# A change to a kernel

A Trainium2 kernel in raw Bass. Each change is traced through the code before it is run; then its result is given, and at the end why.

## The inputs

From the reference program:

~~~python
D_MODEL = 1024
BATCH = 1
SEQ = 256
DEPTH = 2
N_MEM = 256
RMS_EPS = 1e-6
MAX_POS_OFFSET = 1024
MASK_VALUE = -1e30
SSM_GROUPS = 32
SSM_GROUP_CH = 16
SSM_WIDTH = SSM_GROUPS * SSM_GROUP_CH
SSM_STATE = 64
MLA_HEADS = 8
MLA_Q_RANK = 512
MLA_KV_RANK = 256
MLA_NOPE = 64
MLA_ROPE = 32
MLA_V = 64
MLA_WIDTH = MLA_HEADS * MLA_V
ROPE_THETA = 10000.0
Q_BLOCK = 128
HG_HEADS = 4
HG_DK = 128
HG_DV = 128
HG_WIDTH = HG_HEADS * HG_DK
HG_CHUNK = 64
X_HEADS = 4
X_HEAD_DIM = 128
X_WIDTH = X_HEADS * X_HEAD_DIM
D_FF = -(-(8 * D_MODEL) // (3 * 256)) * 256
N_BRANCH = 3
IN_SPLITS = [SSM_WIDTH, MLA_Q_RANK, MLA_KV_RANK, MLA_ROPE,
             HG_HEADS * HG_DK, HG_HEADS * HG_DK, HG_HEADS * HG_DV, HG_HEADS * HG_DV,
             N_BRANCH * D_MODEL]
D_IN = sum(IN_SPLITS)
HEAD_DIM = 64
A_HEADS = 8
A_KV = 1
A_WINDOW = 128
A_QBLOCK = 128
B_HEADS = 8
B_KV = 2
CMP_LEN = 32
CMP_STRIDE = 16
CMP_HIDDEN = 256
SLC_LEN = 64
SLC_TOPN = 8
WIN_LEN = 512
B_QBLOCK = 128
C_HEADS = 16
def setup_inputs(seed=0):
    out = dict(first_inputs(seed))
    for name, value in second_inputs(seed + 1).items():
        if name != "x":
            out[name + "_2"] = value
    return out
def setup_inputs(seed=0):
    import zlib
    import numpy as np
    out = dict(_drawn_inputs(seed))
    spreads = {}
    factors = {'ssm_lam_re': 64.0,
     'ssm_lam_im': 3.712,
     'ssm_b_re': 5.275,
     'ssm_b_im': 5.169,
     'ssm_c_re': 5.256,
     'ssm_c_im': 5.194,
     'ssm_log_step': 3.943,
     'mla_q_norm': 8.0,
     'mla_kv_norm': 4.61,
     'norm_cross': 7.441,
     'norm_mem': 4.862,
     'b_ada_2': 8.0,
     'norm_g_2': 8.0,
     'a_sinks_2': 22.211,
     'cmp_pe_k_2': 8.0,
     'cmp_w1_k_2': 5.437,
     'cmp_w2_k_2': 5.116,
     'cmp_pe_v_2': 8.0,
     'final_g_2': 7.38}
    for name, (base, spread) in spreads.items():
        noise = np.random.default_rng([zlib.crc32(name.encode()), seed]).standard_normal(out[name].shape)
        drawn = base * np.exp(spread * noise) if base else spread * noise
        out[name] = __import__('jax').numpy.asarray(drawn.astype(out[name].dtype))
    for name, factor in factors.items():
        out[name] = (out[name] * factor).astype(out[name].dtype)
    return out
~~~

## The kernel

This version passes the check below. Parts that the changes do not touch are left out, as marked.

~~~python
from contextlib import ExitStack
import math
import numpy as np
import concourse.bass as bass
from concourse import mybir
F32 = mybir.dt.float32
I32 = mybir.dt.int32
U8 = mybir.dt.uint8
ALU = mybir.AluOpType
ACT = mybir.ActivationFunctionType
AXX = mybir.AxisListType.X
P = 128
S = 256
# ... lines 14 to 43 left out
HD = 64
# ... lines 45 to 49 left out
def shape_constants():
# ... lines 51 to 57 left out
    parts["steps"] = np.broadcast_to(np.arange(S), (P, S))
    parts["freq"] = np.broadcast_to((10000.0 ** (-(np.arange(P) % 16).astype(np.float32) / 16.0))[:, None], (P, 1))
# ... lines 60 to 73 left out
    parts["cos2"] = np.cos(ang)
    parts["sin2"] = np.sin(ang)
# ... lines 76 to 98 left out
class Jobs:
    def __init__(self, names, work_done, work_free, bank, first=0):
        self.at = {n: first + i for i, n in enumerate(names)}
# ... lines 102 to 127 left out
class Ring:
    def __init__(self, pieces, landed, done, ring):
        self.pieces, self.landed, self.done, self.ring = pieces, landed, done, ring
        self.at = {p[0]: i for i, p in enumerate(pieces)}
        assert len(self.at) == len(pieces)
    def load(self, sp, before):
        for n, (key, src, kt, cols, last_job, _) in enumerate(self.pieces):
# ... lines 135 to 169 left out
class Attention:
# ... lines 171 to 179 left out
    def pe(self, nc, pe, i):
# ... lines 181 to 199 left out
        if 0 <= i - LAG - 1 < len(self.u):
# ... lines 201 to 210 left out
            for s, v in enumerate(vs):
# ... lines 212 to 217 left out
    def act(self, nc, act, i):
        if i < len(self.u):
# ... lines 220 to 224 left out
            for t in range(TT):
                n = u["keys"][t]
                ins = nc.scalar.activation(self.probs[:, i % PROBS, t, 0:n], b[:, t * S:t * S + n], ACT.Exp,
                                           bias=self.stat(i, 1)[:, t:t + 1], scale=u["scale"],
# ... lines 229 to 240 left out
    def dve(self, nc, dve, link, i):
        if i < len(self.u):
# ... lines 243 to 248 left out
            scaled = u["scale"] == 1.0
# ... lines 250 to 258 left out
            if not scaled:
                link(ins)
                ins = nc.vector.tensor_scalar(self.stat(i, 1), most, -u["scale"], None, ALU.mult)
# ... lines 262 to 287 left out
PAIR_LAG = 2
class PairAttention:
    def __init__(self, units, jobs, ojobs, sems, psum, scratch, stats, ident, base=0):
# ... lines 291 to 294 left out
        self.steps = len(units) + PAIR_LAG + 1
# ... lines 296 to 298 left out
    def row(self, i, h, t, n):
        at = 768 * (i % (PAIR_LAG + 1)) + (128 * h if t == 0 else 256 + 256 * h)
# ... lines 301 to 311 left out
    def pe(self, nc, pe, i):
        if i < len(self.u):
# ... lines 314 to 317 left out
            for at, (q, k) in enumerate(u["parts"]):
# ... lines 319 to 325 left out
        if 0 <= i - PAIR_LAG < len(self.u):
            j = i - PAIR_LAG
# ... lines 328 to 340 left out
        if 0 <= i - PAIR_LAG - 1 < len(self.u):
            j = i - PAIR_LAG - 1
# ... lines 343 to 351 left out
            for s, v in enumerate(vs):
# ... lines 353 to 358 left out
    def act(self, nc, act, i):
# ... lines 360 to 373 left out
        if 0 <= i - PAIR_LAG < len(self.u):
            j = i - PAIR_LAG
# ... lines 376 to 383 left out
    def dve(self, nc, dve, link, i):
# ... lines 385 to 431 left out
        if 0 <= i - PAIR_LAG - 1 < len(self.u):
            u = self.u[i - PAIR_LAG - 1]
# ... lines 434 to 437 left out
def pair_masks(const):
    return [(lambda b: b.rearrange("p h (a k) -> p h a k", k=P)[:, :, 0:4:3, :],
             const("causal").unsqueeze(1).unsqueeze(1).broadcast_to([P, 2, 2, P]))]
def pair_jobs(units, fill=None):
    names = []
    for i in range(len(units) + PAIR_LAG + 1):
        if i < len(units):
            names += [f"{units[i]} scores {n}" for n in range(2)]
        if 0 <= i - PAIR_LAG < len(units):
            u = units[i - PAIR_LAG]
            names += [f"{u} turned {s}" for s in range(1 if u.endswith("cmp") else 2)]
        names += [x for x in (fill or {}).get(i, []) if not x.startswith(("silu", "part"))]
    return names
def tensor_helpers(nc, pe, jobs, ojobs, ring, m):
    ones, ident = m["const"]("ones"), m["const"]("ident")
# ... lines 453 to 461 left out
    def sum_squares_after(name, source, squares, before, summed, nth, outputs, between=None):
# ... lines 463 to 474 left out
    def transposed(name, pieces, c0, src, kt, widths=(P, P), ready=None, tile_ready=None,
# ... lines 476 to 481 left out
        for n, width in enumerate(widths):
# ... lines 483 to 491 left out
    def natural(name, pieces, src, kt, tiles, c0=0, width=512):
        b = jobs.begin(pe, name)
        w = [ring.arrived(pe, p) for p in pieces]
        for n, t in enumerate(tiles):
# ... lines 496 to 532 left out
def approximate_root(nc, dst, src, n, eps):
    return nc.scalar.activation(dst, src, ACT.Abs_reciprocal_sqrt, scale=1.0 / n, bias=eps)
def refine_root(V, link, total, r, t, n):
    link(V.scalar_tensor_tensor(out=t, in0=r, scalar=-0.5 / n, in1=r, op0=ALU.mult, op1=ALU.mult))
    link(V.scalar_tensor_tensor(out=t, in0=total, scalar=n * EPS, in1=t, op0=ALU.add, op1=ALU.mult))
    return V.scalar_tensor_tensor(out=r, in0=t, scalar=1.5, in1=r, op0=ALU.add, op1=ALU.mult)
# ... lines 539 to 545 left out
def causal_masks(const):
    return [(lambda b: b.rearrange("p (a k) -> p a k", k=P)[:, 0:4:3, :],
             const("causal").unsqueeze(1).broadcast_to([P, 2, P]))]
def attention_jobs(units, fill=None):
    names = []
    for i in range(len(units) + LAG + 1):
# ... lines 552 to 555 left out
        names += [x for x in (fill or {}).get(i, []) if not x.startswith(("silu", "part"))]
# ... lines 557 to 579 left out
def layer_plan(layer, before):
# ... lines 581 to 586 left out
    for n, m in enumerate(HG_STEPS):
# ... lines 588 to 600 left out
    names += ["mq rope", "mq0", "mq1", "krope swap", "mq swap", "mk0", "mk1", "mv0", "mv1"]
# ... lines 602 to 611 left out
def layer_o_plan(layer):
    names = ["square latents", "hg out 0", "hg out 1", "ssm out 0", "ssm out 1"] + [f"mla heads{c}" for c in range(4)]
    names += ["square xc", "mem heads0", "mem heads1", "square xf"]
# ... lines 615 to 620 left out
    def wide(key, w, c0, cols, last, of=layer):
        for h in range(2):
            piece(f"{key}.{h}", w, 4 * h, 4, c0, cols, last, of)
# ... lines 624 to 689 left out
def load_raw(eng, layer, a, m, raw_in):
    flag, braw, craw = m["flag"], m["braw"], m["craw"]
# ... lines 692 to 694 left out
    param(braw[:, 0], a["ssm_b_re"][layer].rearrange("(j g) p h -> (g p) j h", g=2))
    param(braw[:, 1], a["ssm_b_im"][layer].rearrange("(j g) p h -> (g p) j h", g=2))
    param(craw[:, 0], a["ssm_c_re"][layer].rearrange("(i g) h p -> (g h) i p", g=8))
    param(craw[:, 1], a["ssm_c_im"][layer].rearrange("(i g) h p -> (g h) i p", g=8))
def first_block_layer(nc, block, layer, a, m, sems, books):
# ... lines 700 to 707 left out
    const, ident, ones = m["const"], m["const"]("ident"), m["const"]("ones")
# ... lines 709 to 753 left out
    bT, cT, braw, craw, rows, srows = (m[n] for n in ("bT", "cT", "braw", "craw", "rows", "srows"))
# ... lines 755 to 760 left out
    step, log_r, turns, mod, absturns, rad, sin_, cos_ = (small(i) for i in range(8))
# ... lines 762 to 790 left out
    for c in range(MLA_H // 2):
# ... lines 792 to 794 left out
        mla_units.append(dict(
# ... lines 796 to 800 left out
            masks=pair_masks(const),
# ... lines 802 to 805 left out
    for h in range(X_H):
        mem_units.append(dict(
            name=X_UNITS[h], keys=(S, S), scale=1.0 / math.sqrt(128), halves=2,
# ... lines 809 to 819 left out
    def _(pe):
# ... lines 821 to 880 left out
        for n, part in enumerate(("re", "im")):
# ... lines 882 to 886 left out
        for n, part in enumerate(("re", "im")):
# ... lines 888 to 917 left out
        for n, level in enumerate(HG_STEPS):
# ... lines 919 to 974 left out
        def ssm_out(i):
# ... lines 976 to 978 left out
            for nth, (w, by, part) in enumerate(((0, 0, 0), (2, 1, 1), (1, 1, 0), (1, 0, 1))):
# ... lines 980 to 997 left out
        def queries(name, tiles, width, heads, c0):
            b = jobs.begin(pe, name)
            for i, tile in enumerate(tiles):
# ... lines 1001 to 1008 left out
        def swap16(name, x, width, after):
            b = jobs.begin(pe, name)
            jobs.evacuated(pe, after)
            close(nc.tensor.matmul(b[:, 0:width], const("swap16"), x, start=True, stop=True))
        pe.wait_ge(sig["latents_normed"], 6)
        queries("mq rope", (0, 1), ROPE, 4, NOPE)
# ... lines 1015 to 1017 left out
        swap16("mq swap", qR, 2 * S, "mq rope")
# ... lines 1019 to 1121 left out
        for u in range(FF_STEPS + DOWN_STEPS):
            down = u >= FF_STEPS
            for job, made in PRODUCTS.items():
                b = jobs.begin(pe, f"{job}{u}")
                for i, p in enumerate(made):
# ... lines 1127 to 1143 left out
    def _(act):
# ... lines 1145 to 1155 left out
        def copy(name, dst, width=2 * S, rows_=P, func=ACT.Copy, scale=1.0):
# ... lines 1157 to 1159 left out
            jobs.release(nc.scalar.activation(dst, b, func, scale=scale), name)
# ... lines 1161 to 1173 left out
        nc.scalar.activation(sin_, turns, ACT.Sin, scale=TWO_PI)
        nc.scalar.activation(cos_, absturns, ACT.Sin, scale=-TWO_PI, bias=m["halfpi"]).then_inc(sig["lam_ready"], 1)
# ... lines 1176 to 1178 left out
        def angles(n):
# ... lines 1180 to 1185 left out
            for i in range(4):
                th = turns[:, 4 * n + i:4 * n + i + 1]
                nc.scalar.activation(t[:, 1, i, :], const("steps"), ACT.Copy, scale=th)
                ins = nc.scalar.activation(t[:, 0, i, :], const("steps"), ACT.Identity, scale=th, bias=m["round"])
            ins.then_inc(sig["angles"], 1)
        def tables(n):
# ... lines 1192 to 1194 left out
            nc.scalar.activation(t[:, 0], t[:, 0], ACT.Sin, scale=-TWO_PI, bias=m["halfpi"])
            nc.scalar.activation(t[:, 1], t[:, 1], ACT.Sin, scale=-TWO_PI).then_inc(sig["tables"], 1)
# ... lines 1197 to 1227 left out
        jobs.release(nc.scalar.activation(cT[:, 2], b, ACT.Copy, scale=-1.0), "cT re")
# ... lines 1229 to 1241 left out
        for n in range(len(HG_STEPS)):
# ... lines 1243 to 1251 left out
            if n == 4:
                tables(0)
                if layer == 0:
                    act.wait_ge(sig["rope_angles"], 1)
                    link(nc.scalar.activation(m["rope_sin"][:, :], turning, ACT.Sin))
                    nc.scalar.activation(m["rope_cos"][:, :], whole_turn, ACT.Sin, scale=-1.0,
# ... lines 1258 to 1286 left out
        copy("mq rope", qR, scale=1.0 / math.sqrt(QK))
        for n in range(2):
            copy(f"mq{n}", qN[:, 2 * n:2 * n + 2, :], scale=1.0 / math.sqrt(QK))
# ... lines 1290 to 1327 left out
        def tail_squares(c):
# ... lines 1329 to 1333 left out
            if layer:
                act.wait_ge(next_sig["par_ready"], 1)
                for k in (2 * c, 2 * c + 1):
                    ins = nc.scalar.activation(gained_square(k), xT[:, k, :], ACT.Square, scale=nfinal(k))
# ... lines 1338 to 1351 left out
    def _(pool):
# ... lines 1353 to 1355 left out
        nc.gpsimd.tensor_copy(srows.rearrange("j (g p) -> j g p", g=2),
                              m["steps_in"].unsqueeze(2).broadcast_to([NPAIR, 2, 64])).then_inc(sig["steps_spread"], 1)
# ... lines 1358 to 1364 left out
        for c, sign in enumerate((1.0, -1.0)):
            for g, half in enumerate(("even", "odd")):
                dst = Cm[c].rearrange("p (i g n) -> p i g n", i=4, g=2)[:, :, g, :]
                ins = nc.gpsimd.tensor_scalar(dst, craw[:, c], const(half), sign, ALU.mult, ALU.mult)
# ... lines 1369 to 1375 left out
    def _(dve):
        link = Chain(dve, dve_step)
        V = nc.vector
# ... lines 1379 to 1418 left out
        def rope_angles():
# ... lines 1420 to 1424 left out
            link(V.tensor_scalar(ang, pos, const("freq"), None, ALU.mult))
# ... lines 1426 to 1444 left out
        link(V.scalar_tensor_tensor(out=turns, in0=lim, scalar=1.0 / TWO_PI, in1=step, op0=ALU.mult, op1=ALU.mult))
        link(V.tensor_scalar(mod, turns, ROUND, ROUND, ALU.add, ALU.subtract))
        link(V.tensor_tensor(turns, turns, mod, ALU.subtract))
        V.scalar_tensor_tensor(out=absturns, in0=turns, scalar=-1.0, in1=turns, op0=ALU.mult,
# ... lines 1449 to 1468 left out
        cb = [c.unsqueeze(2).broadcast_to([P, NPAIR, 16]) for c in (cre, cim)]
        V.tensor_tensor(tb[0], braw[:, 0], cb[0], ALU.mult)
        V.tensor_tensor(tb[1], braw[:, 1], cb[1], ALU.mult)
        V.tensor_tensor(tb[2], braw[:, 1], cb[0], ALU.mult)
        link(V.tensor_tensor(tb[3], braw[:, 0], cb[1], ALU.mult))
        for c, op in enumerate((ALU.subtract, ALU.add)):
# ... lines 1475 to 1494 left out
        if layer == 0:
# ... lines 1496 to 1500 left out
            link(V.tensor_tensor(memT, memT, rstd[:, S:2 * S].unsqueeze(1).broadcast_to([P, KT, S]), ALU.mult))
# ... lines 1502 to 1521 left out
        def exponents(n):
            level = HG_STEPS[n]
            e = E[n % 2]
            if level == "128":
                c4 = cum.rearrange("p (h c) n -> p h c n", c=4)
                e4 = e.rearrange("p (h c n) -> p h c n", h=HG_H, c=4)
                end = [c4[:, :, c, CHUNK:CHUNK + 1].broadcast_to([P, HG_H, CHUNK]) for c in range(4)]
# ... lines 1529 to 1533 left out
                V.tensor_tensor(e4[:, :, 0, :], tot.unsqueeze(2).broadcast_to([P, HG_H, CHUNK]), run[0],
# ... lines 1535 to 1537 left out
            if mm == CHUNK:
                c2 = cum.rearrange("p (n two) c -> p n two c", two=2)
                key, qry = c2[:, :, 0, 1:CHUNK + 1], c2[:, :, 1, 1:CHUNK + 1]
                mid_k = c2[:, :, 0, CHUNK:CHUNK + 1].broadcast_to([P, 8, CHUNK])
                mid_q = c2[:, :, 1, 0:1].broadcast_to([P, 8, CHUNK])
                e3 = e.rearrange("p (n two c) -> p n two c", two=2, c=CHUNK)
                dk, dq = e3[:, :, 0, :], e3[:, :, 1, :]
            else:
# ... lines 1546 to 1548 left out
                mid = v[:, :, :, 0, mm - 1:mm].broadcast_to([P, 16, blocks, mm])
# ... lines 1550 to 1564 left out
        def gather(n):
# ... lines 1566 to 1571 left out
            mask = m["levels"][:, li * P:(li + 1) * P].unsqueeze(1).broadcast_to([P, HG_H, P])
            for t, dst in enumerate((A0[:, :, 0:P], A1)):
# ... lines 1574 to 1614 left out
        def scan(p):
            j = 2 * p
            tb = tab[(p // 2) % 2]
            cos_b, sin_b = (tb[:, c, j % 4:j % 4 + 2, :].unsqueeze(2).broadcast_to([P, 2, 2, S]) for c in range(2))
# ... lines 1619 to 1629 left out
            for i in range(2):
                r = rad[:, j + i:j + i + 1].broadcast_to([P, S])
# ... lines 1632 to 1658 left out
        def rope(name, x):
            n = x.shape[1]
            b = jobs.full(dve, name)[:, 0:n * S].rearrange("p (n t) -> p n t", t=S)
            cs, sn = (m[c][:, :].unsqueeze(1).broadcast_to([P, n, S]) for c in ("rope_cos", "rope_sin"))
            sw = swapped[:, 0:n * S].rearrange("p (n t) -> p n t", t=S)
            V.tensor_tensor(sw, b, sn, ALU.mult)
            jobs.release(V.tensor_tensor(x, x, cs, ALU.mult), name)
            jobs.evacuated(dve, name)
            link(V.tensor_tensor(x, x, sw, ALU.add))
        if layer == 0:
            dve.wait_ge(sig["rope_tables"], 1)
        rope("krope swap", krope.unsqueeze(1))
        rope("mq swap", qR)
# ... lines 1672 to 1693 left out
        def residual(prefix, before=None):
# ... lines 1695 to 1734 left out
        def mix_tokens():
            t = [[hT[:, 4 * half:4 * half + 4, n * P:(n + 1) * P] for n in range(2)] for half in range(2)]
            dve.wait_ge(sig["normed"], 3 * KT)
            for i, (x, y) in enumerate(((t[0][1], t[0][0]), (t[1][1], mixed[0]), (t[1][1], t[0][1]),
# ... lines 1739 to 1788 left out
            link(V.tensor_tensor(ffT[:, 2 * u:2 * u + 2, :].rearrange("p m (n t) -> p m n t", n=2), whole[:, 0],
                                 whole[:, 1], ALU.mult))
            dve.sem_inc(sig["ff_ready"], 1)
            if u in (4, 8):
                mix_down_tokens(u // 4 - 1, range(4))
            if u < 3:
                ada_store(V, dve, link, m, ojobs, *ADA_GAP[layer][u])
        mix_down_tokens(2, (1, 2, 3))
        for u in range(FF_STEPS, FF_STEPS + DOWN_STEPS):
            mix_down(u, (3,))
            c = 2 * (u - FF_STEPS)
            x = [[xT[:, c + m_, n * P:(n + 1) * P] for n in range(2)] for m_ in range(2)]
            def add(to, what):
                return V.tensor_tensor(to, to, what, ALU.add)
            dve.wait_ge(sig["parts_copied"], u + 1)
            b = jobs.full(dve, f"a{u}")
            link(add(x[0][0], one[:, 0:P]))
            jobs.release(add(x[0][0], b[:, S:S + P]), f"a{u}")
            b = jobs.full(dve, f"b{u}")
            link(V.tensor_tensor(two[:, 0:P], one[:, 0:P], b[:, 0:P], ALU.add))
            jobs.release(V.tensor_tensor(four[:, 0:P], two[:, 0:P], b[:, S:S + P], ALU.add), f"b{u}")
            if u + 1 < FF_STEPS + DOWN_STEPS:
                mix_down(u + 1, (0, 1))
            jobs.evacuated(dve, f"b{u}")
            add(x[0][1], four[:, 0:P])
            link(add(x[1][1], four[:, 0:P]))
            link(add(x[1][0], two[:, 0:P]))
            b = jobs.full(dve, f"c{u}")
            add(x[1][1], b[:, 0:P])
            link(add(x[1][0], b[:, 0:P]))
            jobs.release(add(x[1][0], b[:, S:S + P]), f"c{u}")
            if u + 1 < FF_STEPS + DOWN_STEPS:
                mix_down(u + 1, (2,))
            if u == FF_STEPS + 1:
                if layer == 0:
                    params("next params", m["par"][1], next_sig["par_ready"])
                    norm_memory(later_mem, 1, next_sig["mem_normed"])
                else:
                    b = jobs.full(dve, "next params")
                    jobs.release(V.tensor_copy(m["par2"][:, 0:NROWS2], b[:, 0:NROWS2]), "next params")
                    jobs.evacuated(dve, "next params")
                    dve.sem_inc(next_sig["par_ready"], 1)
            if u == FF_STEPS + DOWN_STEPS - 1:
                add_squares(V, dve, link, next_sig["squares"], next_sig["summed"], lambda c: hT[:, 2 * c:2 * c + 2, :], 0)
                if layer:
                    add_squares(V, dve, link, next_sig["gained"], next_sig["gained_summed"], m["gained_pair"], 0)
            b = jobs.full(dve, f"d{u}")
            jobs.release(add(x[0][1], b[:, 0:P]), f"d{u}")
            for job in "acd":
                jobs.evacuated(dve, f"{job}{u}")
            dve.sem_inc(sig["down_added"], 1)
A_UNITS = [f"a{c}" for c in range(4)]
B_UNITS = [f"b{c} {branch}" for c in range(4) for branch in ("slc", "win", "cmp")]
AB_UNITS = A_UNITS + B_UNITS
C_UNITS = [f"c{c}" for c in range(8)]
AB_FILL = {0: ["kvc"], 1: ["ks", "vs"], 2: ["k swap0", "kw swap", "qb0"], 3: ["qb swap0", "hidden k"],
# ... lines 1845 to 1856 stand in the diff
SECOND_O += [f"b heads{c}" for c in range(3)] + ["ada13 turned", "b heads3", "square 2"]
SECOND_O += [f"ada1{n} turned" for n in (4, 5)] + [f"c heads{c}" for c in range(8)] + ["square 3"]
ROWS2 = {}
for _name, _n in (("nfinal", 8), ("ng0", 8), ("ng1", 8), ("final", 8), ("pe_k", 16), ("pe_v", 16)):
    ROWS2[_name] = (sum(n for _, n in ROWS2.values()), _n)
NROWS2 = sum(n for _, n in ROWS2.values())
def second_plan():
    names = ["ada10", "square 0", "square 1", "ada11", "ada12", "qa0", "qa1", "ka", "va", "qa swap0", "qa swap1", "ka swap"]
    names += ["kw", "vw"] + pair_jobs(AB_UNITS, AB_FILL)
    names += [f"even out{c}" for c in range(4)]
    names += ["ada14", "ada15", ] + ODD_FIRST
    names += pair_jobs(C_UNITS, C_FILL)
    names += [f"odd out{c}" for c in range(4)] + [f"final{n}" for n in range(4)]
    return names
def second_pieces(a):
    out = []
    def piece(key, w, k0, kt, c0, cols, last, of=0):
        source = [w[of, k0 * P:(k0 + kt) * P, c0:c0 + cols].rearrange("(k p) n -> p k n", p=P)]
        out.append((key, source, kt, cols, last, 1))
    def wide(key, w, c0, cols, last, of=0):
        for h in range(2):
            piece(f"{key}.{h}", w, 4 * h, 4, c0, cols, last, of)
    def ada(n):
        wide(f"ada1{n}", a["w_ada_2"], 512 * n, 512, f"ada1{n}", 1)
    for n in range(3):
        ada(n)
    w = a["w_in_even_2"]
    wide("qa", w, E_QA, 512, "qa1")
    wide("kva", w, E_KA, 128, "va")
    wide("kvwg", w, E_KW, 280, "vw")
    wide("kvcs", w, E_KC, 512, "vs")
    wide("qb", w, E_QB, 512, "qb1")
    for x in "kv":
        for n in range(2):
            piece(f"w1{x}.{n}", a[f"cmp_w1_{x}_2"], 8 * n, 8, 0, CMP_H, f"hidden {x}")
    wide("zb", w, E_ZB, 512, "zb3")
    wide("za", w, E_ZA, 512, "za3")
    ada(3)
    for n in range(2):
        wide(f"even out{n}", a["w_out_even_2"], 512 * n, 512, f"even out{2 * n + 1}")
    for n in (4, 5):
        ada(n)
    w = a["w_in_odd_2"]
    def seven(key, w, c0):
        for h in range(2):
            piece(f"{key}.{h}", w, 4 * h, 4, c0, 512, f"{key.upper()} {'cd'[h]}")
# ... lines 1903 to 1911 stand in the diff
        wide(f"odd out{n}", a["w_out_odd_2"], 512 * n, 512, f"odd out{2 * n + 1}")
    return out
NPARAM2 = len(ROWS2)
def load_second_params(eng, a, m, param_in):
    rows = m["rows2"]
    def param(dst, src):
        eng.dma_start(dst, src).then_inc(param_in, 16)
    def row(name, src):
        at, n = ROWS2[name]
        param(rows[at:at + n, :], src)
    vec = "(a p) -> a p"
    row("nfinal", a["norm_final"].rearrange(vec, p=P))
    row("ng0", a["norm_g_2"][0].rearrange(vec, p=P))
    row("ng1", a["norm_g_2"][1].rearrange(vec, p=P))
    row("final", a["final_g_2"].rearrange(vec, p=P))
    row("pe_k", a["cmp_pe_k_2"][0].rearrange("(m l) d -> m (l d)", l=2))
    row("pe_v", a["cmp_pe_v_2"][0].rearrange("(m l) d -> m (l d)", l=2))
def second_block(nc, block, a, m, sems, books, out):
    shared = sems["shared"]
    dve_step, act_step = shared["dve_step"], shared["act_step"]
    negmax_ready, rows_ready = shared["negmax_ready"], shared["rows_ready"]
    sig = sems["named"][DEPTH]
    psum = m["psum"]
    jobs, ojobs, ring = books[DEPTH]
    ojobs_before = books[DEPTH - 1][1]
    const, ident, ones = m["const"], m["const"]("ident"), m["const"]("ones")
    xT, hT, par, rstd, rows, ada = m["xT"], m["hT"], m["par2"], m["rstd"], m["rows2"], m["ada"]
    G, QKr, SCR = m["G"], m["QK"], m["SCR"]
    probs, turned = m["probs"], m["turned"]
    qa, qb, z = m["ql"], m["uT"], m["memT"]
    sq = QKr[:, 2048:4096].rearrange("p (k t) -> p k t", t=S)
    gained_sq = QKr[:, 0:2048].rearrange("p (k t) -> p k t", t=S)
    swapped = SCR[:, 0:512].rearrange("p (n t) -> p n t", t=S)
    second_sum = m["newton"][:, S:2 * S]
    raw = QKr[:, 0:1024].rearrange("p (n t) -> p n t", t=S)
    vc = QKr[:, 1024:1280]
    kS = G[:, 0:512].rearrange("p (g t) -> p g t", t=S)
    kW = G[:, 512:1024].rearrange("p (g t) -> p g t", t=S)
    kA = G[:, 1024:1280]
    vS = G[:, 1280:1792].rearrange("p (t g n) -> p t g n", t=TT, g=2)
    vW = G[:, 1792:2304].rearrange("p (t g n) -> p t g n", t=TT, g=2)
    vA = G[:, 2304:2560].rearrange("p (t n) -> p t n", t=TT)
    gl = G[:, 2560:2608].rearrange("p (t n) -> p t n", t=TT)
    KK = [G[:, 2624 + 512 * i:3136 + 512 * i].rearrange("p (g t) -> p g t", t=S) for i in range(2)]
    U = [G[:, 3648 + 480 * i:4128 + 480 * i].rearrange("p (m g c) -> p m g c", m=16, g=2) for i in range(2)]
    hid = [G[:, 4608 + 60 * i:4668 + 60 * i].rearrange("p (h n) -> p h n", h=2) for i in range(2)]
    w2 = [G[:, 4736 + 256 * i:4992 + 256 * i].rearrange("p (h n) -> p h n", h=2) for i in range(2)]
    kC = G[:, 5248:5278]
    vC = G[0:CMP_N, 5280:5536].rearrange("p (g n) -> p g n", g=2)
    sinks = G[:, 5536:5544]
    minus_sinks = G[:, 5544:5552]
    hidden = [G[0:2 * CMP_N, 5552 + 256 * i:5808 + 256 * i] for i in range(2)]
    gs, both = m["small"][:, 0:16], m["small"][:, 16:24]
    qO = QKr[:, 0:2048].rearrange("p (k t) -> p k t", t=S)
    kO = QKr[:, 2048:4096].rearrange("p (k t) -> p k t", t=S)
# ... lines 1967 to 1979 left out
    c_out = G[:, 2048:3584].rearrange("p (k t) -> p k t", t=S)
# ... lines 1981 to 1984 left out
    causal = pair_masks(const)
    scale = HD ** -0.5
# ... lines 1987 to 2002 left out
    a_units = [unit(A_UNITS[c], c, qa, kA, causal + [(lambda b: b[:, :, S:S + P],
                                                      const("window").unsqueeze(1).broadcast_to([P, 2, P]))],
                    [vA[:, s, :] for s in range(TT)], (f"a heads{c}", True, True), raw_store(a_out, c),
                    wait=roped(1, "va"), sink=lambda h, c=c: sinks[:, 2 * c + h:2 * c + h + 1],
                    floor=minus_sinks[:, 2 * c:2 * c + 2].unsqueeze(2).broadcast_to([P, 2, TT])) for c in range(4)]
    b_units = []
    cmpmask = const("cmpmask").rearrange("p (t n) -> p t n", t=TT).unsqueeze(1).broadcast_to([P, 2, TT, CMP_N])
    for c in range(4):
        g = c // 2
        for i, (k, v) in enumerate(((kS[:, g, :], [vS[:, s, g, :] for s in range(TT)]),
# ... lines 2013 to 2021 left out
    c_units = [unit(C_UNITS[c], c, qO, kO[:, c, :], causal, [vO[:, s, c * P:(c + 1) * P] for s in range(TT)],
                    (f"c heads{c}", True, True), raw_store(c_out, c) if c in RAW else stored(0, c),
                    wait=roped(5 + c // 2),
                    v_wait=lambda pe, c=c: pe.wait_ge(sig["seven_made"], SEVENS.index(f"V{c // 4}") + 1))
# ... lines 2026 to 2041 left out
    def _(pe):
# ... lines 2043 to 2046 left out
        def wide(key):
            return [f"{key}.0", f"{key}.1"]
        def swap(name, src, width, after, rows_=P):
# ... lines 2050 to 2052 left out
            close(nc.tensor.matmul(b[:, 0:width], const("swap32"), src, start=True, stop=True))
# ... lines 2054 to 2102 left out
        def out_part(prefix, c, tiles, tile_done):
# ... lines 2104 to 2108 left out
            for n, c0 in enumerate(pair(c)):
# ... lines 2110 to 2116 left out
        def even_tile(k):
            pe.wait_ge(sig["gated"], 1) if k < 4 else ojobs.evacuated(pe, f"b heads{k - 4}")
        def odd_tile(k):
            if k in RAW:
                pe.wait_ge(sig["gated"], 3 if k >= 4 else 2)
            else:
                ojobs.evacuated(pe, f"c heads{k}")
        def ab_fill(i):
            for name in AB_FILL.get(i, []):
                n = int(name[-1]) if name[-1].isdigit() else None
                if name.startswith("silu"):
# ... lines 2128 to 2164 left out
        def last_output(prefix, name, before, nth, between=None):
# ... lines 2166 to 2170 left out
        def seven_job(name):
# ... lines 2172 to 2174 left out
            u = SEVENS.index(key)
            for i, p in enumerate(PRODUCTS[job]):
# ... lines 2177 to 2203 left out
        def odd_job(name):
# ... lines 2205 to 2208 left out
            if "swap" in name:
                x, t = (qO, "q") if name[0] == "q" else (kO, "k")
                if f"{t}{n}" in jobs.at:
                    jobs.evacuated(pe, f"{t}{n}")
                else:
                    pe.wait_ge(sig["seven_made"], SEVENS.index(f"{t.upper()}{n // 2}") + 1)
# ... lines 2215 to 2222 left out
        for i in range(att_c.steps):
            att_c.pe(nc, pe, i)
            for name in C_FILL.get(i, []):
                if name.startswith("part"):
                    out_part("odd", int(name[-1]), range(4), odd_tile)
                elif not name.startswith("silu"):
# ... lines 2229 to 2239 left out
    def _(act):
        link = Chain(act, act_step)
        def copy(name, dst, c0=0, width=2 * S, rows_=P, func=ACT.Copy, last=True, scale=1.0):
# ... lines 2243 to 2245 left out
            ins = nc.scalar.activation(dst, b, func, scale=scale)
# ... lines 2247 to 2268 left out
        for n in range(2):
            copy(f"qa{n}", qa[:, 2 * n:2 * n + 2, :], scale=scale)
# ... lines 2271 to 2286 left out
        def silu(x):
            at, names = SILU[x]
            if isinstance(names, str):
                act.wait_ge(sig["seven_made"], SEVENS.index(names) + 1)
# ... lines 2291 to 2293 left out
            nc.scalar.activation(z[:, at:at + 4, :], z[:, at:at + 4, :], ACT.Silu).then_inc(sig["silu"], 1)
        def ab_fill(i):
            for name in AB_FILL.get(i, []):
# ... lines 2297 to 2299 left out
                if name.startswith("silu"):
                    silu(name[-1])
# ... lines 2302 to 2310 left out
                elif name.startswith("qb"):
                    copy(name, qb[:, 2 * n:2 * n + 2, :], scale=scale)
# ... lines 2313 to 2329 left out
        def odd_copy(name):
            if name[0].isupper():
                key, job = name.split()
                u = SEVENS.index(key)
                if job == "a":
                    b = jobs.full(act, name)
                    if u:
                        jobs.evacuated(act, f"{SEVENS[u - 1]} b")
# ... lines 2338 to 2340 left out
            if name[0] == "q":
                copy(name, qO[:, 2 * n:2 * n + 2, :], scale=scale)
# ... lines 2343 to 2347 left out
        for i in range(att_c.steps):
            att_c.act(nc, act, i)
            for name in C_FILL.get(i, []):
                if name.startswith("silu"):
                    silu(name[-1])
                elif "swap" not in name and not name.startswith("part"):
                    odd_copy(name)
        square(3)
        for n in range(4):
            copy(f"final{n}", o_nat[:, n // 2, 512 * (n % 2):512 * (n % 2) + 512])
    @block.vector
    def _(dve):
        link = Chain(dve, dve_step)
        V = nc.vector
        def gains(n):
            link(V.tensor_scalar(gs[:, 8 * n:8 * n + 8], ada[:, 24 * n + 8:24 * n + 16], 1.0, None, ALU.add))
            link(V.tensor_tensor(gs[:, 8 * n:8 * n + 8], gs[:, 8 * n:8 * n + 8], col(f"ng{n}", 0, 8), ALU.mult))
        gains(0)
        link(V.tensor_tensor(both, gs[:, 0:8], col("nfinal", 0, 8), ALU.mult))
        def scaled(gain, dst, signal, r, after=None):
            for k in range(KT):
                ins = V.scalar_tensor_tensor(out=dst[:, k, :], in0=xT[:, k, :], scalar=gain(k), in1=r,
                                             op0=ALU.mult, op1=ALU.mult)
                ins.then_inc(signal, 1)
                if after and k:
                    after(k - 1)
            if after:
                after(KT - 1)
        def refined(n, book):
            b = book.full(dve, f"square {n}")
            dve.wait_ge(sig["root"], n + 1)
            book.release(refine_root(V, link, b[:, 0:S], rstd[:, 0:S], m["newton"][:, 0:S], D), f"square {n}")
            book.evacuated(dve, f"square {n}")
        def modulated(layer, r, gains):
            def shifted(k):
                shift = ada[:, 24 * layer + k:24 * layer + k + 1]
                dve.wait_ge(sig["scaled"], KT * layer + k + 1)
                V.tensor_scalar(hT[:, k, :], hT[:, k, :], shift, None, ALU.add).then_inc(sig["normed"], 1)
            scaled(lambda k: gains[:, k:k + 1], hT, sig["scaled"], r, shifted)
        def residual(prefix, layer, before):
            for c in range(4):
                if c == 3:
                    add_squares(V, dve, link, sig["squares"], sig["summed"], lambda c: sq[:, 2 * c:2 * c + 2, :], before)
                b = jobs.full(dve, f"{prefix}{c}")
                for i in range(2):
                    k = 2 * c + i
                    ins = V.scalar_tensor_tensor(out=xT[:, k, :], in0=b[:, i * S:(i + 1) * S],
                                                 scalar=ada[:, 24 * layer + 16 + k:24 * layer + 17 + k],
                                                 in1=xT[:, k, :], op0=ALU.mult, op1=ALU.add)
                jobs.release(ins, f"{prefix}{c}")
            jobs.evacuated(dve, f"{prefix}3")
        refined(0, jobs)
        r2 = m["newton"][:, 0:S]
        link(V.tensor_tensor(r2, rstd[:, 0:S], rstd[:, 0:S], ALU.mult))
        b = jobs.full(dve, "square 1")
        jobs.release(V.tensor_tensor(second_sum, b[:, 0:S], r2, ALU.mult), "square 1")
        jobs.evacuated(dve, "square 1")
        V.memset(raw[64:P, 3, :], 0.0).then_inc(sig["small_ready"], 1)
        dve.sem_inc(sig["second_sum"], 1)
        dve.wait_ge(sig["root"], 2)
        link(refine_root(V, link, second_sum, rstd[:, S:2 * S], r2, D))
# ... lines 2409 to 2418 stand in the diff
            jobs.evacuated(dve, name)
            link(V.tensor_tensor(x, x, sw, ALU.add))
        def both_halves(dst, src):
            for half in range(2):
                at = slice(64 * half, 64 * half + 64)
                for g in range(2):
                    ins = V.tensor_copy(dst[at, g, :], src[64 * g:64 * g + 64, :])
            link(ins)
        def roped():
            dve.sem_inc(sig["rope_done"], 1)
        def windows(n):
            jobs.evacuated(dve, "kvc")
            src = (raw[:, 0, :], vc)[n]
            for g in range(2):
                V.tensor_copy(KK[n][0:64, g, :], src[64 * g:64 * g + 64, :])
                ins = V.tensor_copy(KK[n][64:P, g, 0:S - 1], src[64 * g:64 * g + 64, 1:S])
            link(V.memset(KK[n][64:P, :, S - 1:S], 0.0))
            v = KK[n].rearrange("p g (c m two) -> p m g c two", m=8, two=2)
            for mh in range(2):
                pe_ = col("pe_k" if n == 0 else "pe_v", 8 * mh, 8).unsqueeze(2).unsqueeze(3)
                ins = V.tensor_tensor(U[n][:, 8 * mh:8 * mh + 8, :, :], v[:, :, :, mh:mh + CMP_N, 0],
                                      pe_.broadcast_to([P, 8, 2, CMP_N]), ALU.add)
            ins.then_inc(sig["windows"], 1)
        def gated(dst, src, silus, *stores):
            for name in stores:
                ojobs.evacuated(dve, name)
            dve.wait_ge(sig["silu"], silus)
            V.tensor_tensor(dst, dst, src, ALU.mult).then_inc(sig["gated"], 1)
        for c in range(2):
            rope(f"qa swap{c}", qa[:, 2 * c:2 * c + 2, :])
        rope("ka swap", raw[:, 3:4, :])
        for half in range(2):
            ins = V.tensor_copy(kA[64 * half:64 * half + 64, :], raw[0:64, 3, :])
        link(ins)
        roped()
        dve.wait_ge(sig["small_in"], 16 * 5)
        link(V.tensor_scalar(minus_sinks, sinks, -1.0, None, ALU.mult))
        for n in range(3):
            ada_store(V, dve, link, m, ojobs, 1, n)
        for i in range(att_ab.steps):
            if i == 6 + PAIR_LAG + 1:
                dve.wait_ge(sig["silu"], 1)
            att_ab.dve(nc, dve, link, i)
            if i == 2:
                rope("k swap0", raw[:, 0:2, :])
                windows(0)
                both_halves(kS, raw[:, 1, :])
                rope("kw swap", raw[:, 2:3, :])
                both_halves(kW, raw[:, 2, :])
                jobs.evacuated(dve, "vw")
                roped()
                windows(1)
            if i in (3, 6):
                c = (3, 6).index(i)
                rope(f"qb swap{c}", qb[:, 2 * c:2 * c + 2, :])
                roped()
            if i == 15:
                ada_store(V, dve, link, m, ojobs, 1, 3)
                gains(1)
                gated(z[:, 0:4, :], a_out, 2, *(f"a heads{c}" for c in range(4)))
        dve.wait_ge(sig["x_normed"], KT)
        residual("even out", 0, 4)
        def mix_weights(u, which):
            if u == len(SEVENS):
                return
            key = SEVENS[u].lower()
# ... lines 2485 to 2488 left out
                x, y, op = ((q[1][0], q[1][1], ALU.add), (sums[0], q[0][0], ALU.subtract),
                            (q[0][0], q[1][0], ALU.subtract), (q[0][1], sums[1], ALU.subtract))[i]
                link(V.tensor_tensor(sums[i], x, y, op))
                dve.sem_inc(sig["weights_mixed"], 1)
        def mix_tokens():
            t = [[hT[:, 4 * half:4 * half + 4, n * P:(n + 1) * P] for n in range(2)] for half in range(2)]
            dve.wait_ge(sig["normed"], 2 * KT)
            for i, (x, y) in enumerate(((t[0][1], t[0][0]), (t[1][1], mixed[0]), (t[1][1], t[0][1]),
                                        (t[1][0], mixed[1]))):
                link(V.tensor_tensor(mixed[i], x, y, ALU.subtract))
                dve.sem_inc(sig["tokens_mixed"], 1)
        def by_two(x):
            return x.rearrange("p (g t) -> p g t", g=2)
        def seven_store(name):
            key, job = name.split()
            u, h = SEVENS.index(key), int(key[1])
            if key[0] == "V":
                def to(m_, n):
                    return by_two(vO[:, n, 512 * h + 256 * m_:512 * h + 256 * m_ + 256])
            else:
                whole = {"Q": qO, "K": kO, "Z": z}[key[0]][:, 4 * h:4 * h + 4, :]
                def to(m_, n):
                    return whole.rearrange("p (g m) (n t) -> p g m n t", m=2, n=2)[:, :, m_, n, :]
            b = jobs.full(dve, name)
            first, second = b[:, 0:S], b[:, S:2 * S]
            if job == "a":
                dve.wait_ge(sig["parts_copied"], u + 1)
                jobs.release(V.tensor_tensor(to(0, 0), by_two(one), by_two(second), ALU.add), name)
            elif job == "b":
                link(V.tensor_tensor(two, one, first, ALU.add))
                jobs.release(V.tensor_tensor(four, two, second, ALU.add), name)
                mix_weights(u + 1, (0, 1))
                jobs.evacuated(dve, name)
            elif job == "c":
                V.tensor_tensor(to(1, 1), by_two(four), by_two(first), ALU.add)
                link(V.tensor_tensor(three, two, first, ALU.add))
                jobs.release(V.tensor_tensor(to(1, 0), by_two(three), by_two(second), ALU.add), name)
                mix_weights(u + 1, (2,))
            else:
                jobs.release(V.tensor_tensor(to(0, 1), by_two(four), by_two(first), ALU.add), name)
                for x in "acd":
                    jobs.evacuated(dve, f"{key} {x}")
                dve.sem_inc(sig["seven_made"], 1)
                mix_weights(u + 1, (3,))
        refined(2, ojobs)
        modulated(1, rstd[:, 0:S], gs[:, 8:16])
        mix_tokens()
        mix_weights(0, range(4))
        for name in ODD_FIRST:
            if name[0].isupper():
                seven_store(name)
            elif name == "q swap0":
                rope(name, qO[:, 0:2, :])
            elif name == "ko swap0":
                rope(name, kO[:, 0:2, :])
                roped()
# ... lines 2545 to 2551 stand in the diff
            att_c.dve(nc, dve, link, i)
            for name in C_FILL.get(i, []):
                if name[0].isupper():
                    seven_store(name)
# ... lines 2556 to 2567 stand in the diff
        refined(3, ojobs)
        scaled(lambda k: col("final", k), hT, sig["normed"], rstd[:, 0:S])
def load_weights(nc, block, a, m, sems, ring):
    first, second = sems["named"][0], sems["named"][DEPTH]
    half_const = CONST_AT["ones"][1]
    @block.sync
    def _(sp):
        def put(dst, src, signal):
            sp.dma_start(dst, src).then_inc(signal, 16)
        def input_in(name, dst):
            for half in range(2):
                at = slice(half * D // 2, (half + 1) * D // 2)
                put(dst[:, :, at], a[name][0, :, at].rearrange("(t p) n -> p t n", p=P), first[f"{name}_in{half}"])
        def memory_in():
            input_in("mem", m["G"][:, 0:2048].rearrange("p (t n) -> p t n", t=TT))
            put(m["const_tile"][:, half_const:], a["c_const"][:, half_const:], first["const_in"])
            load_raw(sp, 0, a, m, first["raw_in"])
        def tables_in():
            put(m["vm"][:, :, :].rearrange("p t n -> p (t n)"), a["c_levels"], first["levels_in"])
            put(m["kv"][:, 0, :].bitcast(I32), a["positions"][0].partition_broadcast(P), first["positions_in"])
            load_second_params(sp, a, m, second["rows_in"])
        def next_layer():
            sp.wait_ge(first["hg_gated"], 1)
            load_rows(sp, 1, a, m, sems["named"][1]["rows_in"])
            load_raw(sp, 1, a, m, sems["named"][1]["raw_in"])
        def small_params():
            put(m["sinks"], a["a_sinks_2"][0].partition_broadcast(P), second["small_in"])
            for n, x in enumerate("kv"):
                for half in range(2):
                    put(m["w2"][n][:, :, 64 * half:64 * half + 64],
                        a[f"cmp_w2_{x}_2"][0].rearrange("(h p) n -> p h n", p=P), second["small_in"])
        put(m["const_tile"][:, 0:half_const], a["c_const"][:, 0:half_const], first["ident_in"])
        input_in("x", m["QK"][:, 0:2048].rearrange("p (t n) -> p t n", t=TT))
        load_rows(sp, 0, a, m, first["rows_in"])
        ring.load(sp, {"0 hq.0": memory_in, "0 ql.0": tables_in, "0 glu gate.0": next_layer, "2 qb.0": small_params})
def build(nc, a, out):
    with ExitStack() as ctx:
        def sb(name, shape, dt=F32):
            return ctx.enter_context(nc.sbuf_tensor(name, shape, dt))
        def sem(name):
            return ctx.enter_context(nc.semaphore(name))
        m = {}
        m["const_tile"] = sb("const", [P, NCONST])[:, :]
        m["levels"] = sb("levels", [P, 8 * P], U8)[:, :]
        m["reset"] = sb("reset", [P, 4 * (CHUNK + 1)])[:, :]
        m["const"] = lambda name: m["const_tile"][:, CONST_AT[name][0]:CONST_AT[name][1]]
        m["ring"] = sb("ring", [P, RING, 2048])
        for name in ("xT", "hT", "memT"):
            m[name] = sb(name, [P, KT, S])[:, :, :]
        m["G"] = sb("G", [P, 6176])
        m["QK"] = sb("QK", [P, 4096])
        m["SCR"] = sb("SCR", [P, 5120])
        m["par"] = [sb(f"par{n}", [P, NROWS + NPAIR]) for n in range(DEPTH)]
        m["c_wide"] = sb("c_wide", [P, KT, 32])[:, :, :]
        m["ada"] = sb("ada", [P, 48])[:, :]
        m["rows"] = sb("rows", [P, P])
# ... lines 2624 to 2637 left out
        m["pair_scratch"] = (m["SCR"][:, 2560:2560 + 768 * (PAIR_LAG + 1)], m["SCR"][:, 512:2048])
# ... lines 2639 to 2649 left out
        m["braw"] = sb("braw", [P, 2, NPAIR, 16])
# ... lines 2651 to 2672 left out
        books, pieces, before, o_before = [], [], 0, 0
        for stage, (plan, o_plan) in enumerate(plans()):
# ... lines 2675 to 2681 left out
        for stage, book in enumerate(books):
# ... lines 2683 to 2689 left out
    out, before = [], 0
# ... lines 2691 to 2717 left out
~~~

## The check

Each version is built for the chip and then run in the instruction-level simulator with its race detector on. The run must end, and the outputs must be finite and agree with the reference within bounds. A version can fail by a data race, a semaphore race, a deadlock, NaN or inf, wrong values, a read of memory that it has not written, or a refusal by the build. The simulator fills memory that was never written with NaN and refuses most reads of bytes that still belong to an earlier tile. The race detector takes semaphore waits and drains, with what follows from them, as order. Queue order serves between TensorE's matmuls and transposes, except in the row-tile case below; on another engine it does not order a compute instruction's write after an earlier compute instruction's read, whatever the distance. It also counts as data races, when nothing orders them, two engines on one PSUM bank and 32-partition quadrant, reads included; two matmuls from different row tiles of one tiling mode into one bank and quadrant; and two Pool instructions in which different Q7 cores both read or both write the same 16 partitions, the cores being counted from each operand's start partition. A wait on an engine's compute instruction covers its earlier compute instructions. Most reads of SBUF or PSUM bytes last written under another tensor's name are refused, padding included.

## Change 1, to the kernel above

~~~diff
--- before.py
+++ after.py
@@ -1845,12 +1845,12 @@
            4: ["hidden v", "hidden k turned"], 5: ["hidden v turned", "qb1", "k cmp", "v cmp"], 6: ["qb swap1", "zb0"],
            7: ["zb1", "zb2"], 8: ["zb3", "silu b"], 9: ["za0"], 10: ["za1"], 12: ["za2"], 13: ["ada13"], 14: ["za3", "silu a"], 15: ["part ada13"],
            16: ["part 0", "part 1"], 17: ["part 2"]}
-C_FILL = {0: ["q1", "k1"], 1: ["q swap1", "ko swap1", "Z0 a", "Z0 b"], 2: ["q2", "Z0 c"],
-          3: ["k2", "q swap2", "ko swap2", "Z0 d", "silu c"], 4: ["q3", "V1 a", "V1 b"],
-          5: ["k3", "q swap3", "ko swap3", "V1 c", "V1 d"], 6: ["Z1 a", "Z1 b"], 7: ["Z1 c", "Z1 d", "silu d"],
+C_FILL = {0: ["q1", "k1"], 1: ["q swap1", "ko swap1", "Q1 a", "Q1 b"], 2: ["Q1 c", "Q1 d", "K1 a"],
+          3: ["K1 b", "q swap2", "q swap3", "K1 c", "K1 d", "ko swap2"], 4: ["ko swap3", "Z0 a", "Z0 b", "Z0 c", "Z0 d", "silu c"],
+          5: ["V1 a", "V1 b", "V1 c"], 6: ["V1 d", "Z1 a", "Z1 b"], 7: ["Z1 c", "Z1 d", "silu d"],
           8: ["part 0", "part 1"], 9: ["part 2"]}
-SEVENS = ["V0", "Z0", "V1", "Z1"]
-RAW = {0: 0, 4: 4, 5: 5}
+SEVENS = ["V0", "Q1", "K1", "Z0", "V1", "Z1"]
+RAW = {0: 0, 1: 1, 4: 4, 5: 5}
 ODD_FIRST = ["q0", "k0", "q swap0", "V0 a", "V0 b", "ko swap0", "V0 c", "V0 d"]
 SILU = {"a": (0, ["za0", "za1", "za2", "za3"]), "b": (4, ["zb0", "zb1", "zb2", "zb3"]), "c": (0, "Z0"), "d": (4, "Z1")}
 SECOND_O = [f"ada1{n} turned" for n in range(3)] + [f"a heads{c}" for c in range(4)]
@@ -1903,9 +1903,9 @@
     wide("q0", w, 0, 512, "q1")
     wide("k0", w, 1024, 512, "k1")
     seven("v0", w, 2048)
+    seven("q1", w, 512)
+    seven("k1", w, 1536)
     seven("z0", w, 3072)
-    wide("q1", w, 512, 512, "q3")
-    wide("k1", w, 1536, 512, "k3")
     seven("v1", w, 2560)
     seven("z1", w, 3584)
     for n in range(2):
@@ -2409,10 +2409,13 @@
         link(V.tensor_tensor(r2, rstd[:, 0:S], rstd[:, S:2 * S], ALU.mult))
         modulated(0, r2, both)
         scaled(lambda k: col("nfinal", k), xT, sig["x_normed"], rstd[:, 0:S])
-        def rope(name, x):
+        scaled_turns = [m["braw"][:, i].rearrange("p j h -> p (j h)") for i in range(2)]
+        for i, c in enumerate(("cos2", "sin2")):
+            V.tensor_scalar(scaled_turns[i], const(c), scale, None, ALU.mult)
+        def rope(name, x, turns=None):
             n = x.shape[1]
             b = jobs.full(dve, name)[:, 0:n * S].rearrange("p (n t) -> p n t", t=S)
-            cs, sn = (const(c).unsqueeze(1).broadcast_to([P, n, S]) for c in ("cos2", "sin2"))
+            cs, sn = (c.unsqueeze(1).broadcast_to([P, n, S]) for c in turns or (const("cos2"), const("sin2")))
             sw = swapped[:, 0:n, :]
             V.tensor_tensor(sw, b, sn, ALU.mult)
             jobs.release(V.tensor_tensor(x, x, cs, ALU.mult), name)
@@ -2545,7 +2548,7 @@
         for n in (4, 5):
             ada_store(V, dve, link, m, ojobs, 1, n)
         for i in range(att_c.steps):
-            if i == 1 + PAIR_LAG + 1:
+            if i == 2 + PAIR_LAG + 1:
                 dve.wait_ge(sig["silu"], 3)
             if i == 6 + PAIR_LAG + 1:
                 dve.wait_ge(sig["silu"], 4)
@@ -2556,12 +2559,12 @@
                 elif "swap" in name:
                     n = int(name[-1])
                     if name[0] == "q":
-                        rope(name, qO[:, 2 * n:2 * n + 2, :])
+                        rope(name, qO[:, 2 * n:2 * n + 2, :], scaled_turns if n >= 2 else None)
                     else:
                         rope(name, kO[:, 2 * n:2 * n + 2, :])
                         roped()
             if i == 5:
-                gated(z[:, 0, :], c_out[:, 0, :], 3, "c heads0")
+                gated(z[:, 0:2, :], c_out[:, 0:2, :], 3, "c heads0", "c heads1")
             if i == 8:
                 gated(z[:, 4:6, :], c_out[:, 4:6, :], 4, "c heads4", "c heads5")
         residual("odd out", 1, 8)
~~~

### Trace

1. Hunks, in order.
 - `C_FILL`, `SEVENS`, `RAW`: Q1 and K1 become seven-product keys. Jobs q2, q3, k2, k3 disappear, Z0, V1 and Z1 move later, and unit c1 joins `RAW` (`c_out` tile 1, `G[:, 2304:2560]`).
 - `second_pieces`: pieces q1.* and k1.* become `seven` pieces, loaded before z0.
 - `rope`: gains `turns`. Two added DVE instructions write `m["braw"]` with cos2 and sin2 times `scale`.
 - The wait for silu 3 moves from step 4 to step 5.
 - q swap2 and q swap3 use `scaled_turns`; `gated` covers `z[:, 0:2, :]`.

2. Scaling. The old q2 and q3 went through `copy(name, qO..., scale=scale)`; the Q1 store writes qO tiles 4 to 7 unscaled. Is the factor lost or doubled? Rope forms x·cos + swap(x)·sin. With both tables times `scale`, the result is scaled once. n >= 2 selects exactly tiles 4 to 7; q swap0 and q swap1 keep the plain tables on already scaled q0 and q1. The keys are unscaled, as before. Closed.

3. The table buffer. `braw` is `sb("braw", [P, 2, NPAIR, 16])`. With 32 groups in pairs, NPAIR is 16, so one half is 256 columns, equal to S and to the width of cos2. The source, destination and immediate use a `tensor_scalar` form used elsewhere on VectorE; all operands are SBUF. Its DMA writes and its DVE reads belong to the two earlier layers; the printed reads are `V.tensor_tensor(tb[..], braw[..])`, closed by a `link`. The new writes carry no `link` themselves. Are they visible at q swap2? The Trainium skill's VectorE page warns that the drain between operations does not make same-engine read-after-write safe, so a wait is needed. Before C step 3, DVE passes many linked instructions (`link(V.tensor_tensor(x, x, sw, ALU.add))` in qa swap0 already), and a wait on a later DVE instruction covers earlier ones. Closed. Whether left-out lines of the second block reuse `braw` is not printed.

4. Python scope. `scale` is set in `second_block`. The new loop binds `i` and `c` inside `_(dve)` only; the generator in `rope` has its own `c`. The unit lambdas bind `c=c`. Closed.

5. Offsets and names. `seven("q1", w, 512)` and `seven("k1", w, 1536)` keep the old columns. Pieces "q1.0" and "q1.1" keep their names; jobs "q1" (second half of q0) and "Q1 a" differ in case, so no key collides. Pieces end at "Q1 c", "Q1 d", "K1 c" and "K1 d", all in the plan. `seven_store` has `{"Q": qO, "K": kO, "Z": z}`, so h=1 writes tiles 4 to 7. The body of `seven_job` is left out; the store treats Q and K as it treats Z.

6. Swap waits. "q2" is no longer in `jobs.at`, so PE takes the other branch: q swap2 and q swap3 wait for `seven_made` 2 (Q1 index 1), ko swap2 and ko swap3 for 3. Q1 d is at step 2; K1 d stands before ko swap2 at step 3. DVE increments `seven_made` only after `jobs.evacuated` of a, c and d, so the stores are complete. Closed.

7. Unit waits. ko swap0 to ko swap3 bring `rope_done` to 5, 6, 7 and 8. Units 4 and 5 wait for 7, given in step 3 after q swap2; unit 4 scores at step 4. Units 6 and 7 wait for 8, given at step 4, after q swap3 in step 3. V1 has index 4, so units 4 and up wait for 5; V1 d is stored at step 6, and unit 4 multiplies its values at step 4+3 = 7. Closed with one step to spare.

8. Silu and gate. "silu c" waits for `SEVENS.index("Z0") + 1` = 4, met by Z0 d in DVE step 4; ACT does it after its own step 4 copies. DVE then waits for silu 3 at step 5, before unit 2's store (5-3 = 2), the first unit outside `RAW`. Does unit 1 at step 4 need it? No, it is now `raw_store(c_out, c)`. `gated` at step 5 waits "c heads0" and "c heads1", stored at steps 3 and 4. In `odd_tile`, k=1 waits for `gated` 2; the AB gate gives 1 and step 5 gives 2. Parts begin at step 8. Closed.

9. Ring. `mix_weights(1, (0, 1))` runs in V0 b and needs both halves of its weights: item 0 takes q[1][0] and q[1][1]. In the old order, from q0.0, z0.1 is the eighth piece, and q0 is held until job "q1", which PE reaches only after unit 0's scores, which need ko swap0, later on DVE. So the old order can run only with at least 8 slots. With 8: q1.* takes the old place of z0.*; k1.* replaces q0 (free after step 0) and is wanted in Q1 b, step 1; z0 replaces k0 (free after step 0), wanted in step 3; v1 replaces v0, wanted in step 4; z1 replaces q1 (Q1 d, step 2), wanted in step 5; odd out0 replaces k1, odd out1 z0. Nothing waits on a later job. Closed.

10. Job positions. Unless a pair crosses the wrap of the bank cycle, both heads are masked in one view of two score jobs (`b[:, :, S:S + P]`). Can new fill counts put a pair across the wrap of the bank cycle? New fill counts 2, 4, 3, 6, 5, 3, 3, 2 give C starts 0, 4, 10, 17, 27, 36, 43, 50 from the first C score. The old starts were 0, 4, 10, 16, 24, 31, 40, 46. For the unchanged AB part they are 0, 3, 7, 14, 20, 26, 34, 40, 46, 50, 55, 60, 63, 68, 73, 77, which meet every residue modulo 3, 4, 5, 6 and 8. Modulo 7 only 2 is missing; C starts at 98, residue 0, and the old C start 16 meets 2. So every start already occurs for any cycle of 3 to 8 banks. Closed.

11. Live temporaries. `one` now lives from K1 a (step 2) to K1 b (step 3), over an attention step; `two` and `four` live over q swap2 and q swap3. Is `one` overwritten? ACT's next write is for Z0 a, after `jobs.evacuated(act, "K1 b")`. Rope writes only `swapped` (SCR 0 to 512); pair scratch is SCR 512 to 2048 and 2560 to 4864. The definition of `one` is left out. `two` and `four` already lived over an attention step between Z0 b and Z0 c.

12. Fresh reads. `c_out` tile 1 is written by unit 1 under the name G before `gated` reads it. Its bytes held `vA`, last read in AB. Left-out lines 1967 to 1979 could place something else there; the printed names do not.

13. Precision. Q1 and K1 now come from sums and differences of fp32 blocks, as V and Z do; the extra rounding enters the softmax exponent for half of the heads, and should stay small in fp32.

14. Weighing. No fault follows from a printed line. The riskiest new access is the read of `scaled_turns` in q swap2, closed by the links between. Unprinted aliases of `braw`, `one` and `c_out` tile 1 remain as residual risk. The forecast is a pass.

Verdict before the run: it passes the check (chance of passing: 77 in 100).

### Result

The version passed the check.

## Why change 1 passed

A near version deadlocked:

~~~text
DeadlockException: Deadlock detected!
simulate(): machine quiescent with 15 timeline(s) still parked — deadlock:
  Core 0: ACT waits for DVE, DVE waits for ACT.
  Core 0: ACT is stuck at I-12520 (Activation, kernel.py:370): negmax_ready (Sem121) is 36 and must be >= 37. DVE I-13336 (TensorReduce, kernel.py:404) would add 1, but comes 3 instructions after I-13332, where DVE is stuck; 3 more instructions would add to it.
  Core 0: DVE is stuck at I-13332 (EventSemaphore, just before kernel.py:391): silu_2 (Sem252) is 2 and must be >= 3. ACT I-12532 (Activation, kernel.py:2294) would add 1, but comes 9 instructions after I-12520, where ACT is stuck; 1 more instruction would add to it.
[cut]
~~~

From that version to this one:

~~~diff
--- before.py
+++ after.py
@@ -2549,5 +2549,5 @@
             ada_store(V, dve, link, m, ojobs, 1, n)
         for i in range(att_c.steps):
-            if i == 1 + PAIR_LAG + 1:
+            if i == 2 + PAIR_LAG + 1:
                 dve.wait_ge(sig["silu"], 3)
             if i == 6 + PAIR_LAG + 1:
~~~

The new schedule could break most easily at the DVE wait for silu 3. `C_FILL` now puts "Z0 d" and "silu c" in step 4, and ACT runs its step 4 fill only after `att_c.act(nc, act, i)`, which needs that step's `negmax_ready` from DVE. A DVE wait at the head of step 4 therefore waits on something behind its own step.

The near version has `if i == 1 + PAIR_LAG + 1:`, which is step 4. Its message shows the cycle: DVE is stuck with `silu_2` at 2 and needing 3, just before its attention work. ACT is stuck with `negmax_ready` at 36 and needing 37; DVE I-13336 would add it, 3 instructions behind the wait. The silu, ACT I-12532, stands 9 instructions behind ACT's stall.

`if i == 2 + PAIR_LAG + 1:` moves the wait to step 5. By then DVE has stored Z0 d in its step 4 fill and ACT can run the silu.

The delay is safe because `RAW` now holds 1: unit 1, stored at step 4, goes to `c_out`, and the later `gated(z[:, 0:2, :], ...)` multiplies it. Unit 2, the first that `stored(0, c)` handles, is reached at step 5. The rule comes from the code and the message: in-order engines must not each wait on an instruction behind the other's stall.

On a chip. No chip run of this version is shown, and a pass in the simulator leaves that open.

The trace in hindsight. The forecast was right. Step 8 decided it: it places "silu c" after ACT's step 4, puts the wait at step 5, and shows that unit 1 no longer needs the silu. It did not spell out that the same wait at step 4 would deadlock.

No conclusion proved to be false, but three remarks are loose. In step 1, Z1 moves later only in job order: it keeps steps 6 and 7. In step 7, "V1 d" stands in the step 6 fill, the last before unit 4's values at step 7, so no whole step is spare. In step 11, rope also writes `x` in place, not `swapped` alone. The step 10 starts, 0 to 50 for C and 0 to 77 for AB, recount correctly, as does C at 98. Step 10 assumed a cycle of 3 to 8 banks, and step 9 inferred the ring size; both rest on left-out lines. Step 5 took `seven_job` partly on trust.

The pass settles, for the simulator, the doubts over `braw`, `one`, `c_out` tile 1 and the added rounding.

To carry over. When a producer moves to a later pipeline step, place each wait on it against the engines' order within that step: the wait must not precede work the producer's engine needs to reach it, and must still precede the first real consumer.
